# A change to a kernel

A Trainium2 kernel in raw Bass for eight cores. Each change is traced through the code before it is run; then its result is given, and at the end why.

## The inputs

From the reference program:

~~~python
D_MODEL = 2048
BATCH = 4
SEQ = 2048
DEPTH = 2
DEC_BATCH = 32
DEC_SEQ = 8
PAST_LEN = 16384
N_A_LAYERS = DEPTH // 2
N_B_LAYERS = DEPTH - N_A_LAYERS
GLA_HEADS = 4
GLA_KEY_DIM = D_MODEL // 2
GLA_VALUE_DIM = D_MODEL
GLA_DK = GLA_KEY_DIM // GLA_HEADS
GLA_DV = GLA_VALUE_DIM // GLA_HEADS
GLA_GATE_RANK = 16
GLA_GATE_TEMP = 16.0
GLA_CHUNK = 64
SWA_HEAD_DIM = 64
SWA_HEADS = D_MODEL // SWA_HEAD_DIM
SWA_KV_HEADS = 4
SWA_WIDTH = SWA_HEADS * SWA_HEAD_DIM
WINDOW = 128
ATTN_BLOCK = WINDOW
RMS_EPS = 1e-6
def setup_inputs(seed: int = 0) -> dict:
    key = jax.random.key(seed)
    ks = jax.random.split(key, 20)
    f32 = jnp.float32
    D = D_MODEL
    n_in_a = 2 * GLA_KEY_DIM + 2 * GLA_VALUE_DIM + GLA_GATE_RANK
    win_rows = min(WINDOW, PAST_LEN)
    nrm = lambda k_, shp, sc: jax.random.normal(k_, shp, f32) * sc
    return {
        'x_prompt': nrm(ks[0], (BATCH, SEQ, D), 1.0),
        'x_sample': nrm(ks[1], (DEC_BATCH, DEC_SEQ, D), 1.0),
        'state_gla': nrm(ks[2], (N_A_LAYERS, DEC_BATCH, GLA_HEADS, GLA_DK, GLA_DV), 0.3),
        'cache_k_win': nrm(ks[3], (DEC_BATCH, win_rows, SWA_KV_HEADS, SWA_HEAD_DIM), 1.0),
        'cache_v_win': nrm(ks[4], (DEC_BATCH, win_rows, SWA_KV_HEADS, SWA_HEAD_DIM), 1.0),
        'g_norm_a': 1.0 + nrm(ks[5], (N_A_LAYERS, D), 0.02),
        'w_in_a': nrm(ks[6], (N_A_LAYERS, D, n_in_a), D ** -0.5),
        'w_gate_up': nrm(ks[7], (N_A_LAYERS, GLA_GATE_RANK, GLA_KEY_DIM), GLA_GATE_RANK ** -0.5),
        'b_gate': nrm(ks[8], (N_A_LAYERS, GLA_KEY_DIM), 0.1),
        'g_onorm_a': 1.0 + nrm(ks[9], (N_A_LAYERS, GLA_VALUE_DIM), 0.02),
        'w_out_a': nrm(ks[10], (N_A_LAYERS, GLA_VALUE_DIM, D), GLA_VALUE_DIM ** -0.5),
        'g_norm_kv': 1.0 + nrm(ks[11], (D,), 0.02),
        'w_kv': nrm(ks[12], (D, 2 * SWA_KV_HEADS * SWA_HEAD_DIM), D ** -0.5),
        'g_norm_b': 1.0 + nrm(ks[13], (N_B_LAYERS, D), 0.02),
        'w_in_b': nrm(ks[14], (N_B_LAYERS, D, 2 * SWA_WIDTH), D ** -0.5),
        'sinks': nrm(ks[15], (N_B_LAYERS, SWA_HEADS), 1.0),
        'w_out_b': nrm(ks[16], (N_B_LAYERS, SWA_WIDTH, D), SWA_WIDTH ** -0.5),
        'g_final': 1.0 + nrm(ks[17], (D,), 0.02),
    }
~~~

## The kernel

This version passes the check below. Parts that the changes do not touch are left out, as marked.

~~~python
import numpy as np
from contextlib import ExitStack
import concourse.bass as bass
import concourse.mybir as mybir
from concourse.bass_utils import run_bass_kernel_spmd
F32 = mybir.dt.float32
BF16 = mybir.dt.bfloat16
AF = mybir.ActivationFunctionType
ALU = mybir.AluOpType
AX = mybir.AxisListType
D = 2048
NEG = -30000.0
EPS = 1e-6
# ... lines 14 to 23 left out
        self.t = st.enter_context(nc.sbuf_tensor("arena", [128, nbytes // 2], BF16))
        self.lo = 0
        self.hi = nbytes
    def at(self, off, shape, dt):
        esz = 4 if dt == F32 else 2
        n = _prod(shape[1:]) * esz
        assert off % 4 == 0 and off + n <= self.n, (off, n, self.n)
        a = self.t[:, off // 2:(off + n) // 2]
        if dt != BF16:
            a = a.bitcast(dt)
        if len(shape) == 3:
            a = a.rearrange("p (a b) -> p a b", b=shape[2])
        elif len(shape) == 4:
            a = a.rearrange("p (a b c) -> p a b c", b=shape[2], c=shape[3])
        return a
    def setrange(self, lo, hi):
        self.lo, self.hi = lo, hi
    def alloc(self, shape, dt):
        esz = 4 if dt == F32 else 2
        n = (_prod(shape[1:]) * esz + 63) // 64 * 64
        assert self.lo + n <= self.hi, ("arena overflow", self.lo, n, self.hi)
        a = self.at(self.lo, shape, dt)
        self.lo += n
        return a
# ... lines 48 to 55 left out
    def done(self, name, *key, by=1):
        n = self.count[name] = self.count.get(name, 0) + by
        k = (name,) + key
        if not self.live:
            assert k not in self.value, k
            self.value[k] = n
            return None, by
        assert self.value[k] == n, k
        return self._sem(name), by
    def dma(self, name, *key):
        return self.done(name, *key, by=16)
    def at(self, name, *key):
        if not self.live:
            return None, 0
        return self._sem(name), self.value[(name,) + key]
# ... lines 71 to 79 left out
def build_program():
    nc = bass.Bass("TRN2", target_bir_lowering=False)
    def din(name, shape, dt=F32):
        return nc.dram_tensor(name, list(shape), dt, kind="ExternalInput").ap()
    def dout(name, shape, dt=F32):
        return nc.dram_tensor(name, list(shape), dt, kind="ExternalOutput").ap()
    xw = din("xw", [2048, D]); xs = din("xs", [32, D])
    st_in = din("st_in", [4, 4, 256, 512])
# ... lines 88 to 99 stand in the diff
    kwin_o = dout("kwin", [128, 256]); vwin_o = dout("vwin", [128, 256])
    kwins_o = dout("kwin_s", [4, 128, 256]); vwins_o = dout("vwin_s", [4, 128, 256])
    h1s = nc.dram_tensor("h1s", [1056, D], F32).ap()
    with ExitStack() as st:
        S = Signals(nc, st)
        done, dma, at = S.done, S.dma, S.at
# ... lines 106 to 113 stand in the diff
        gvec = sbt("gvec", [128, 3, 16], F32)
        sinkT = sbt("sinkT", [128, 16], F32); pmask = sbt("pmask", [128, 1], F32); es = sbt("es", [128, 16], F32); epm = sbt("epm", [128, 1], F32)
        ones = sbt("ones", [128, 2, 64], BF16)
        wglow_f = sbt("wglow_f", [128, 16, 16], F32); wglow = sbt("wglow", [128, 16, 16], BF16)
        rs0 = sbt("rs0", [128, 8], F32); rs1 = sbt("rs1", [128, 10], F32)
        rs2 = sbt("rs2", [128, 10], F32); rs3 = sbt("rs3", [128, 9], F32)
        ss0 = sbt("ss0", [128, 8], F32); ss1 = sbt("ss1", [128, 10], F32)
        ss2 = sbt("ss2", [128, 10, 4], F32); ss3 = sbt("ss3", [128, 9, 4], F32)
        ARENA = (nc.sbuf_bytes_remaining - 1024) // 64 * 64
        A = Arena(nc, st, ARENA)
        psum = [st.enter_context(nc.psum_tensor(f"ps{i}", [128, 512], F32)) for i in range(8)]
        psb = [p[:].bitcast(BF16) for p in psum]
# ... lines 126 to 144 stand in the diff
        qTm = A.alloc([128, 4, 2, 32], BF16)
        klTs = A.alloc([128, 2, 32], BF16)
# ... lines 147 to 149 left out
        sso = [A.alloc([128, 10], F32) for _ in range(2)]
        rst = [A.alloc([128, 10], F32) for _ in range(2)]
        G0 = A.lo
        gq = A.alloc([128, 2, 1184], F32)
# ... lines 154 to 164 stand in the diff
        kT = A.at(R2, [128, 4, 1184], BF16)
        vt = A.at(R2 + 9472, [128, 10, 4, 64], BF16)
        kTc = A.at(R3, [128, 4, 512], BF16)
# ... lines 168 to 201 left out
        def slotT(i):
            return 32 if i == 9 else 128
        def xrows(i):
            return xs if i == 9 else xw[(7 + i) * 128:(8 + i) * 128, :]
        PLOADS = [(p, xw[p * 128:(p + 1) * 128, :], 128) for p in range(7)]
# ... lines 207 to 218 stand in the diff
            WL.append((("r", h), [(w_in_a[:, 4096 + 512 * h:4096 + 512 * (h + 1)], 0)], ("r", h, 9)))
# ... lines 220 to 227 left out
        WN = {name: n for n, (name, _, _) in enumerate(WL)}
        def wtile(*name):
            return wbuf[WN[name] % 2]
        def on_act(n):
            return n % 2 == 1
        def side(n):
            return "A" if on_act(n) else "D"
        BANK = {}
        HCHUNKS = [(0, 384), (384, 384), (768, 288)]
# ... lines 237 to 246 left out
        def tensor(e):
            nbank = {"proj": 0, "tr": 0}
            freed = {b: None for b in range(8)}
            def pick(kind, *key):
                nbank[kind] += 1
                BANK[key] = b = {"proj": (0, 1), "tr": (2, 3)}[kind][nbank[kind] % 2]
                if freed[b]:
                    e.wait_ge(*at(*freed[b]))
                return b
            def take(b, *key):
                BANK[key] = b
                if freed[b]:
                    e.wait_ge(*at(*freed[b]))
                return b
            def project(b, xTt, c0, T, wt, wc, nco, *key):
                for k in range(15):
                    e.matmul(psum[b][:T, 0:nco], lhsT=xTt[:, k, c0:c0 + T], rhs=wt[:, k, wc:wc + nco], start=k == 0, stop=False)
                e.matmul(psum[b][:T, 0:nco], lhsT=xTt[:, 15, c0:c0 + T], rhs=wt[:, 15, wc:wc + nco], start=False, stop=True).then_inc(*done(*key))
            def transposes(b, pv, src, n, T, *key):
# ... lines 266 to 331 stand in the diff
                    for i in CTILES[c]:
                        e.wait_ge(*at("glow", "m", i))
                b = take((5, 7, 4)[c], "lg", h, dc, c)
                e.matmul(psum[b][:, 0:n], lhsT=wgu[:, h * 256 + dc * 128:h * 256 + (dc + 1) * 128], rhs=glowT[0:16, c0:c0 + n], start=True, stop=True).then_inc(*done("lg", h, dc, c))
# ... lines 336 to 427 left out
            def recurrence(h):
                e.wait_ge(*at(f"w{WN['r', h] % 2}", "r", h))
                for i, T in MS:
                    b = pick("proj", "r", h, i)
                    project(b, xT, i * 128, T, wtile("r", h), 0, 512, "r", h, i)
                    freed[b] = ("srt", h, i)
                    if i == 0:
# ... lines 435 to 447 stand in the diff
                recurrence(h)
# ... lines 449 to 585 left out
                    OB(blk, s, T)
# ... lines 587 to 654 stand in the diff
                    e.wait_ge(*at("lg", h, dc, c))
                    act(gq[:, dc, c0:c0 + n], psum[BANK["lg", h, dc, c]][:, 0:n], AF.Exp, scale=-1.0, bias=nbn[:, 2 * h + dc:2 * h + dc + 1]).then_inc(*done("nle", h, dc, c))
# ... lines 657 to 660 left out
                def gates(dc):
# ... lines 662 to 666 left out
                    act(gk[:, dc, :], gk[:, dc, :], AF.Exp, scale=1.0 / 16).then_inc(*done("ek", h, dc))
                if h:
                    e.wait_ge(*at("Ss", h - 1, 3, 1))
                    e.wait_ge(*at("T", h - 1, 8, 1))
# ... lines 671 to 678 stand in the diff
                L(0)
# ... lines 680 to 697 left out
            def recurrence(h):
# ... lines 699 to 731 left out
                act(rst[h % 2][:], rst[h % 2][:], AF.Exp, scale=-0.5).then_inc(*done("ro", h))
            def norm2(slot):
                T = slotT(slot)
                e.wait_ge(*at("ss1", slot))
# ... lines 736 to 745 stand in the diff
                recurrence(h)
# ... lines 747 to 840 left out
            for blk in range(1, 4):
                for s, T in HS:
                    SQ3(blk, s, T)
                    if blk == 3:
# ... lines 845 to 847 left out
                        act(rs3[:T, s:s + 1], rs3[:T, s:s + 1], AF.Exp, scale=-0.5).then_inc(*done("rs3", s))
        def vector(e):
            def tt(out, in0, in1, op):
# ... lines 851 to 905 stand in the diff
                    e.wait_ge(*at("p", h, i))
                    e.tensor_scalar(out=v_s[:T, i, :], in0=v_s[:T, i, :], scalar1=rst[h % 2][:T, i:i + 1], scalar2=None, op0=ALU.mult).then_inc(*done("og", h, i))
# ... lines 908 to 916 left out
                    e.tensor_tensor_scan(out=gk[:, dc, :], data0=maskc[:, :], data1=gq[:, dc, :], initial=0.0, op0=ALU.mult, op1=ALU.add).then_inc(*done("cum", h, dc))
# ... lines 918 to 929 left out
            def queries_keys(h):
                def mask(c):
                    b = BANK["sc", h, c]
                    e.wait_ge(*at("sc", h, c))
# ... lines 934 to 940 stand in the diff
                    e.wait_ge(*at("ebl", h, dc))
                    bb = ebl[:, dc, 9:13].unsqueeze(2).broadcast_to([128, 4, 8])
                    tt(els[:, dc, :].rearrange("p (a b) -> p a b", b=8), gk[:, dc, 1152:1184].rearrange("p (a b) -> p a b", b=8), bb, ALU.mult).then_inc(*done("els", h, dc))
# ... lines 944 to 964 left out
            def recurrence(h):
                for i, T in MS:
# ... lines 967 to 977 left out
                    tt(v_s[:T, i, :], psum[BANK["o", h, i]][:T, :], srt[i % 2][:T, :], ALU.mult).then_inc(*done("p", h, i))
                    if 4 <= i < 8:
                        j = i - 4
                        for dc in range(2):
# ... lines 982 to 991 stand in the diff
                recurrence(h)
            OG(3)
            def OT(blk, slot, T):
                pv = psb[bank("htr", blk, slot)][:, 0:4 * T].rearrange("p (a b) -> p a b", b=T)
# ... lines 996 to 1015 left out
            for blk in range(4):
                for slot, T in MS:
# ... lines 1018 to 1024 left out
                    if m >= 3:
                        pb, ps = divmod(m - 3, 10)
                        e.wait_ge(*at("h1b", pb, ps))
                        if ps >= 1:
                            e.wait_ge(*at(f"h1s{m % 3}", pb, ps))
                    tt(h1p[m % 3][:T, :], psum[b][:T, :], xpc[m % 3][:T, :], ALU.add).then_inc(*done("h1p", blk, slot))
                    if m:
                        pb, ps = divmod(m - 1, 10)
                        OT(pb, ps, slotT(ps))
                    if blk == 1 and slot in (1, 3, 5, 7):
                        j = slot // 2
# ... lines 1036 to 1155 left out
        def gpsimd(e):
            def wload(name):
                n = WN[name]
                _, parts, _ = WL[n]
                wb = wbuf[n % 2]
                if n >= 2:
                    e.wait_ge(*at(*WL[n - 2][2]))
                for ap, off in parts:
                    nco = ap.shape[1]
                    src = ap.rearrange("(k p) n -> p k n", p=128)
                    for kh in range(2):
                        last = kh == 1 and off == parts[-1][1]
# ... lines 1168 to 1176 stand in the diff
                wload(("r", h))
            wload(("oa", 0))
# ... lines 1179 to 1191 left out
            for slot, T in HS:
                e.wait_ge(*at("y", slot))
                if slot < 8:
                    e.dma_start(out=y_o[slot * 128:(slot + 1) * 128, :].rearrange("p (a b) -> p a b", b=512), in_=h2[:, :, slot, :]).then_inc(*dma("yout", slot))
                else:
# ... lines 1197 to 1210 stand in the diff
                        e.wait_ge(*at(f"sS{j}", "out", h - 1))
                    e.dma_start(out=sSf[j][:], in_=st_in[j, h].rearrange("(c p) e -> p c e", p=128)).then_inc(*dma(f"sS{j}", "in", h))
# ... lines 1213 to 1280 left out
def _consts():
# ... lines 1282 to 1284 left out
    c = {}
# ... lines 1286 to 1298 stand in the diff
    c["segm"] = segm
    maskc = np.ones((128, 1184), np.float32)
# ... lines 1301 to 1312 left out
        for half in range(2):
# ... lines 1314 to 1332 left out
def kernel(x_prompt, x_sample, state_gla, cache_k_win, cache_v_win, g_norm_a, w_in_a, w_gate_up, b_gate,
# ... lines 1334 to 1337 left out
    w_in_a = f(w_in_a)[0]; w_out_a = f(w_out_a)[0]; w_kv = f(w_kv); w_in_b = f(w_in_b)[0]; w_out_b = f(w_out_b)[0]
# ... lines 1339 to 1342 left out
    pk = lambda v: np.ascontiguousarray(f(v).reshape(16, 128).T)
    gvec = np.ascontiguousarray(np.stack([pk(g_norm_a), pk(g_norm_kv), pk(g_norm_b)], axis=1))
    bc = lambda v, n: np.ascontiguousarray(np.broadcast_to(f(v).reshape(1, n), (128, n)))
# ... lines 1346 to 1355 stand in the diff
        b, half = core // 2, core % 2
        if half == 0:
# ... lines 1358 to 1378 left out
    for core in range(8):
        b, half = core // 2, core % 2
# ... lines 1381 to 1391 left out
~~~

## The check

Each version is built for the chip and then run in the instruction-level simulator with its race detector on. The run must end, and the outputs must be finite and agree with the reference within bounds. A version can fail by a data race, a semaphore race, a deadlock, NaN or inf, wrong values, a read of memory that it has not written, or a refusal by the build. The simulator fills memory that was never written with NaN and refuses most reads of bytes that still belong to an earlier tile.

## Change 1, to the kernel above

~~~diff
--- before.py
+++ after.py
@@ -88,12 +88,12 @@
     ck = din("ck", [4, 128, 256]); cv = din("cv", [4, 128, 256])
     w_in_a = din("w_in_a", [D, 6160]); w_out_a = din("w_out_a", [D, D])
     w_kv = din("w_kv", [D, 512]); w_in_b = din("w_in_b", [D, 4096]); w_out_b = din("w_out_b", [D, D])
-    wglow_d = din("wglow", [128, 16, 16]); wgu_d = din("wgu", [16, 1024]); bgate_d = din("bgate_bc", [128, 1024])
+    wglow_d = din("wglow", [128, 16, 16]); wgu_d = din("wgu", [16, 1024])
     bgT_d = din("bgT", [128, 8]); gonT_d = din("gonT", [128, 16]); maskc_d = din("maskc", [128, 1184], BF16)
     gvec_d = din("gvec", [128, 3, 16]); gfin_d = din("gfin_bc", [128, D])
     sinkT_d = din("sinkT", [128, 16]); pmask_d = din("pmask", [128, 1])
     ident_d = din("ident", [128, 128], BF16)
-    glac_d = din("glac", [128, 3, 128]); segi_d = din("segi", [128, 1]); segm_d = din("segm", [128, 4])
+    glac_d = din("glac", [128, 2, 128]); segm_d = din("segm", [128, 4])
     Ep_d = din("E_p", [4, 128, 2, 1024], BF16); Es_d = din("E_s", [4, 128, 5, 256], BF16)
     y_o = dout("y", [1024, D]); ys_o = dout("ys", [32, D])
     sfin_o = dout("sfin", [4, 256, 512]); ssamp_o = dout("ssamp", [4, 4, 256, 512])
@@ -106,8 +106,8 @@
         sbt = lambda name, shape, dt: st.enter_context(nc.sbuf_tensor("sb_" + name, shape, dt))
         wbuf = [sbt(f"wbuf{i}", [128, 16, 512], BF16) for i in range(2)]
         ident = sbt("ident", [128, 128], BF16)
-        glac = sbt("glac", [128, 3, 128], F32)
-        segi = sbt("segi", [128, 1], F32); segm = sbt("segm", [128, 4], F32)
+        glac = sbt("glac", [128, 2, 128], F32)
+        one1 = sbt("one1", [128, 1], F32); segm = sbt("segm", [128, 4], F32)
         nbg = sbt("nbg", [128, 8], F32); nbn = sbt("nbn", [128, 8], F32); gonT = sbt("gonT", [128, 16], F32)
         maskc = sbt("maskc", [128, 1184], BF16)
         wgu = sbt("wgu", [16, 1024], BF16)
@@ -126,19 +126,17 @@
         R1, R2, R3 = 0, 37888, 75776
         xT = A.at(R1, [128, 16, 1184], BF16)
         ogT = A.at(R2, [128, 16, 1184], BF16)
-        A.setrange(R2, R3)
-        xf = [A.alloc([128, D], F32) for _ in range(3)]
-        xb = [A.alloc([128, D], BF16) for _ in range(2)]
-        junk = A.alloc([128, D], BF16)
         A.setrange(R3, ARENA)
         kdn = A.alloc([128, 10, 256], BF16)
         qdT = A.alloc([128, 2, 1184], BF16)
         kdT = A.alloc([128, 2, 1184], BF16)
         scm = A.alloc([128, 10, 128], BF16)
+        P0 = A.lo
         Sf = A.alloc([128, 4, 2, 512], F32)
+        glowT = A.alloc([128, 1184], BF16)
+        P1 = A.lo
         sSf = [A.alloc([128, 2, 512], F32) for _ in range(4)]
         v_s = A.alloc([128, 10, 512], BF16)
-        glowT = A.alloc([128, 1184], BF16)
         srt = [A.alloc([128, 512], F32) for _ in range(2)]
         sqj = A.alloc([128, 512], BF16)
         Sb = [A.alloc([128, 2, 512], BF16) for _ in range(2)]
@@ -154,11 +152,21 @@
         gk = A.alloc([128, 2, 1184], F32)
         A.setrange(G0, A.lo)
         sSb = [A.alloc([128, 2, 512], BF16) for _ in range(4)]
-        A.setrange(G0, A.hi)
-        nl = [A.alloc([128, 256], F32) for _ in range(3)]
-        eb = [A.alloc([128, 256], F32) for _ in range(2)]
-        eblp = A.alloc([128, 7, 2], F32)
-        bgate = A.alloc([128, 1024], F32)
+        A.setrange(R2, R3)
+        xTp = A.alloc([128, 16, 896], BF16)
+        MT0 = A.lo
+        MT = A.alloc([128, 16, 256], BF16)
+        A.setrange(R3, P0)
+        gqp = A.alloc([128, 2, 896], F32)
+        gkp = A.alloc([128, 2, 896], F32)
+        glowTp = A.alloc([128, 896], BF16)
+        ntp = A.alloc([128, 2], F32)
+        A.setrange(P1, ARENA)
+        xf = [A.alloc([128, D], F32) for _ in range(2)] + [A.at(MT0, [128, D], F32)]
+        kdTp = A.alloc([128, 2, 896], BF16)
+        kdnp = A.alloc([128, 7, 256], BF16)
+        xbp = [A.alloc([128, D], BF16) for _ in range(7)]
+        xbm = A.alloc([128, D], BF16)
         HB0 = ARENA - 33792
         hbT = A.at(HB0, [128, 16, 1056], BF16)
         hkvT = A.at(R1, [128, 16, 1184], BF16)
@@ -207,12 +215,17 @@
         MLOADS = [(i, xrows(i), slotT(i)) for i in range(10)]
         MS = [(i, slotT(i)) for i in range(10)]
         HS = [(i, 32 if i == 8 else 128) for i in range(9)]
+        PCHUNKS = [(0, 512), (512, 384)]
+        PTILES = [(0, 1, 2, 3), (4, 5, 6)]
+        XF = {("p", t): f"xf{t % 3}" for t in range(7)} | {("m", n): f"xf{n % 2}" for n in range(10)}
         CHUNKS = [(0, 384), (384, 384), (768, 416)]
         CTILES = [(0, 1, 2), (3, 4, 5), (6, 7, 8, 9)]
         WL = []
-        for h in range(4):
-            WL.append((("k", h), [(w_in_a[:, 1024 + 256 * h:1024 + 256 * (h + 1)], 0)], ("kp", h, 6)))
-            WL.append((("vp", h), [(w_in_a[:, 2048 + 512 * h:2048 + 512 * (h + 1)], 0)], ("vp", h, 6)))
+        for kind, h in (("k", 0), ("k", 1), ("vp", 0), ("k", 2), ("vp", 1), ("k", 3), ("vp", 2), ("vp", 3)):
+            if kind == "k":
+                WL.append((("k", h), [(w_in_a[:, 1024 + 256 * h:1024 + 256 * (h + 1)], 0)], ("pkt", h, 1, 1)))
+            else:
+                WL.append((("vp", h), [(w_in_a[:, 2048 + 512 * h:2048 + 512 * (h + 1)], 0)], ("ps", h, 1)))
         for h in range(4):
             WL.append((("v", h), [(w_in_a[:, 2048 + 512 * h:2048 + 512 * (h + 1)], 0)], ("pv", h, 9)))
             WL.append((("qk", h), [(w_in_a[:, 256 * h:256 * (h + 1)], 0), (w_in_a[:, 1024 + 256 * h:1024 + 256 * (h + 1)], 256)], ("qk", h, 2, 3)))
@@ -266,66 +279,78 @@
                 for j in range(n - 1):
                     e.transpose(out=pv[:, j, :], in_=src(j), identity=ident[:T, :T])
                 e.transpose(out=pv[:, n - 1, :], in_=src(n - 1), identity=ident[:T, :T]).then_inc(*done(*key))
-            def load_x(ph, loads, n0):
-                def glow(slot, T):
-                    c0 = slot * 128
-                    e.wait_ge(*at("xT", ph, slot, 1))
-                    b = take(4 + slot % 2, "glowmm", ph, slot)
+            def XTR(ph, slot, T, src):
+                e.wait_ge(*at("xb" + side(slot), ph, slot))
+                for half in range(2):
+                    b = pick("tr", "xtr", ph, slot, half)
+                    pv = psb[b][:, 0:8 * T].rearrange("p (a b) -> p a b", b=T)
+                    transposes(b, pv, lambda j: src[:T, (half * 8 + j) * 128:(half * 8 + j + 1) * 128], 8, T, "xtr", ph, slot, half)
+                    freed[b] = ("xT", ph, slot, half)
+            def GLOW(ph, slot, T, cols):
+                c0 = slot * 128
+                e.wait_ge(*at("xT", ph, slot, 1))
+                b = take(6 + slot % 2, "glowmm", ph, slot)
+                for k in range(15):
+                    e.matmul(psum[b][0:16, 0:T], lhsT=wglow[:, k, :], rhs=cols[:, k, c0:c0 + T], start=k == 0, stop=False)
+                e.matmul(psum[b][0:16, 0:T], lhsT=wglow[:, 15, :], rhs=cols[:, 15, c0:c0 + T], start=False, stop=True).then_inc(*done("glowmm", ph, slot))
+                freed[b] = ("glow", ph, slot)
+            def XU(n):
+                if n < 10:
+                    XTR("m", n, slotT(n), xbm)
+                if 1 <= n <= 10:
+                    GLOW("m", n - 1, slotT(n - 1), xT)
+            def PLG(h):
+                for dc in range(2):
+                    for c, (c0, n) in enumerate(PCHUNKS):
+                        b = take(6 + c, "plg", h, dc, c)
+                        if h == 0 and dc == 0:
+                            for t in PTILES[c]:
+                                e.wait_ge(*at("glow", "p", t))
+                        e.matmul(psum[b][:, 0:n], lhsT=wgu[:, h * 256 + dc * 128:h * 256 + (dc + 1) * 128], rhs=glowTp[0:16, c0:c0 + n],
+                                 start=True, stop=True).then_inc(*done("plg", h, dc, c))
+                        freed[b] = ("pnle", h, dc, c)
+            def PKT(h):
+                wt = wtile("k", h)
+                e.wait_ge(*at(f"w{WN['k', h] % 2}", "k", h))
+                for c, (c0, n) in enumerate(PCHUNKS):
+                    for dc in range(2):
+                        b = take((0, 1, 4, 5)[2 * c + dc], "pkt", h, c, dc)
+                        for k in range(15):
+                            e.matmul(psum[b][:, 0:n], lhsT=wt[:, k, dc * 128:(dc + 1) * 128], rhs=xTp[:, k, c0:c0 + n], start=k == 0, stop=False)
+                        e.matmul(psum[b][:, 0:n], lhsT=wt[:, 15, dc * 128:(dc + 1) * 128], rhs=xTp[:, 15, c0:c0 + n], start=False, stop=True).then_inc(*done("pkt", h, c, dc))
+                        freed[b] = ("pkd", h, c, dc)
+            def PKN(h):
+                for c in range(2):
+                    e.wait_ge(*at("pkd", h, c, 1))
+                    b = pick("tr", "pkn", h, c)
+                    for i, t in enumerate(PTILES[c]):
+                        for dc in range(2):
+                            mm = e.transpose(out=psb[b][:, i * 256 + dc * 128:i * 256 + (dc + 1) * 128], in_=kdTp[:, dc, t * 128:(t + 1) * 128], identity=ident[:, :])
+                    mm.then_inc(*done("pkn", h, c))
+                    freed[b] = ("kdnp", h, c)
+            def PM(h):
+                for q in range(8):
+                    b = take((4, 5, 0, 1)[q % 4], "pm", h, q)
+                    if q == 0:
+                        e.wait_ge(*at("kdnp", h, 0))
+                        e.wait_ge(*at("kdnp", h, 1))
+                    for j in range(2):
+                        c0 = (2 * q + j) * 128
+                        for t in range(7):
+                            mm = e.matmul(psum[b][:, j * 256:(j + 1) * 256], lhsT=xbp[t][:, c0:c0 + 128], rhs=kdnp[:, t, :], start=t == 0, stop=t == 6)
+                    mm.then_inc(*done("pm", h, q))
+                    freed[b] = ("MT", h, q)
+            def PS(h):
+                wt = wtile("vp", h)
+                e.wait_ge(*at(f"w{WN['vp', h] % 2}", "vp", h))
+                for dc in range(2):
+                    b = take(4 + dc, "ps", h, dc)
                     for k in range(15):
-                        e.matmul(psum[b][0:16, 0:T], lhsT=wglow[:, k, :], rhs=xT[:, k, c0:c0 + T], start=k == 0, stop=False)
-                    e.matmul(psum[b][0:16, 0:T], lhsT=wglow[:, 15, :], rhs=xT[:, 15, c0:c0 + T], start=False, stop=True).then_inc(*done("glowmm", ph, slot))
-                    freed[b] = ("glow", ph, slot)
-                for n, (slot, rows, T) in enumerate(loads):
-                    for half in range(2):
-                        if half == 0:
-                            e.wait_ge(*at("xb", ph, slot))
-                        b = pick("tr", "xtr", ph, slot, half)
-                        pv = psb[b][:, 0:8 * T].rearrange("p (a b) -> p a b", b=T)
-                        transposes(b, pv, lambda j: xb[(n0 + n) % 2][:T, (half * 8 + j) * 128:(half * 8 + j + 1) * 128], 8, T, "xtr", ph, slot, half)
-                        freed[b] = ("xT", ph, slot, half)
-                    if n:
-                        glow(*loads[n - 1][::2])
-                glow(*loads[-1][::2])
-            def prefix(h):
-                def G1(i):
-                    e.wait_ge(*at("glow", "p", i))
-                    b = take(4 + i % 2, "lg", "p", h, i)
-                    e.matmul(psum[b][:, 0:256], lhsT=glowT[0:16, i * 128:(i + 1) * 128], rhs=wgu[:, h * 256:(h + 1) * 256], start=True, stop=True).then_inc(*done("lg", "p", h, i))
-                    freed[b] = ("nlr", "p", h, i)
-                def G2(i):
-                    gi, bg = i % 3, 4 + i % 2
-                    e.wait_ge(*at("nl", "p", h, i))
-                    b = take(6 + i % 2, "cum", "p", h, i)
-                    e.matmul(psum[b][:, 0:256], lhsT=glac[:, 1, :], rhs=nl[gi][:, :], start=True, stop=True).then_inc(*done("cum", "p", h, i))
-                    freed[b] = ("eb", "p", h, i)
-                    e.matmul(psum[bg][:, 256:257], lhsT=nl[gi][:, 0:128], rhs=segi[:, 0:1], start=True, stop=True)
-                    e.matmul(psum[bg][:, 257:258], lhsT=nl[gi][:, 128:256], rhs=segi[:, 0:1], start=True, stop=True).then_inc(*done("seg", "p", h, i))
-                    freed[bg] = ("eb", "p", h, i)
-                G1(0)
-                G1(1)
-                G2(0)
-                for i in range(7):
-                    if i + 2 < 7:
-                        G1(i + 2)
-                    if i + 1 < 7:
-                        G2(i + 1)
-                    if i == 0:
-                        e.wait_ge(*at(f"w{WN['k', h] % 2}", "k", h))
-                    b = pick("proj", "kp", h, i)
-                    project(b, xT, i * 128, 128, wtile("k", h), 0, 256, "kp", h, i)
-                    freed[b] = ("kl", h, i)
-                e.wait_ge(*at(f"w{WN['vp', h] % 2}", "vp", h))
-                for i in range(7):
-                    b = pick("proj", "vp", h, i)
-                    project(b, xT, i * 128, 128, wtile("vp", h), 0, 512, "vp", h, i)
-                    freed[b] = ("vp" + side(i), h, i)
-                for i in range(7):
-                    e.wait_ge(*at("vp" + side(i), h, i))
-                    e.wait_ge(*at("kl", h, i))
-                    for dc in range(2):
-                        b = take((7, 5)[dc], "su", "p", h, i, dc)
-                        e.matmul(psum[b][:, :], lhsT=kdn[:, i, dc * 128:(dc + 1) * 128], rhs=v_s[:, i, :], start=True, stop=True).then_inc(*done("su", "p", h, i, dc))
-                        freed[b] = ("Sf", "p", h, i, dc)
+                        if dc == 0 and k % 2 == 0:
+                            e.wait_ge(*at("MT", h, k // 2))
+                        e.matmul(psum[b][:, :], lhsT=MT[:, k, dc * 128:(dc + 1) * 128], rhs=wt[:, k, :], start=k == 0, stop=False)
+                    e.matmul(psum[b][:, :], lhsT=MT[:, 15, dc * 128:(dc + 1) * 128], rhs=wt[:, 15, :], start=False, stop=True).then_inc(*done("ps", h, dc))
+                    freed[b] = ("Sp", h, dc)
             def LG(h, dc, c):
                 c0, n = CHUNKS[c]
                 if h == 0 and dc == 0:
@@ -435,13 +460,28 @@
                         KN(h, 2)
                         SC(h, 2)
                     ST(h, i)
-            e.wait_ge(*at("cst", "last"))
+            e.wait_ge(*at("cst", "first"))
             e.wait_ge(*at("wglow",))
+            for t in range(7):
+                XTR("p", t, 128, xbp[t])
+                if t:
+                    GLOW("p", t - 1, 128, xTp)
+            GLOW("p", 6, 128, xTp)
             e.wait_ge(*at("wgu",))
-            load_x("p", PLOADS, 0)
+            PLG(0)
+            PKT(0)
+            PLG(1)
             for h in range(4):
-                prefix(h)
-            load_x("m", MLOADS, 7)
+                PKN(h)
+                XU(3 * h)
+                if h < 3:
+                    PKT(h + 1)
+                if h < 2:
+                    PLG(h + 2)
+                XU(3 * h + 1)
+                PM(h)
+                XU(3 * h + 2)
+                PS(h)
             for h in range(4):
                 values(h)
                 queries_keys(h)
@@ -587,68 +627,58 @@
         def scalar(e):
             def act(out, in_, func, **kw):
                 return e.activation(out=out, in_=in_, func=func, **kw)
-            consts = ((ident, ident_d), (wglow_f, wglow_d), (gvec, gvec_d), (glac, glac_d), (segi, segi_d), (maskc, maskc_d),
-                      (nbg, bgT_d), (gonT, gonT_d), (segm, segm_d), (sinkT, sinkT_d), (pmask, pmask_d), (bgate, bgate_d))
-            for n, (dst, src) in enumerate(consts):
-                e.dma_start(out=dst[:], in_=src).then_inc(*dma("cst", "last" if n == len(consts) - 1 else n))
+            for n, (dst, src) in enumerate(((ident, ident_d), (gvec, gvec_d), (wglow_f, wglow_d), (nbg, bgT_d))):
+                e.dma_start(out=dst[:], in_=src).then_inc(*dma("cst", "first" if n == 3 else n))
             e.wait_ge(*at("ss0",))
-            def load_x(ph, loads, n0, ss, rs):
-                def glow(slot, T):
-                    e.wait_ge(*at("glowmm", ph, slot))
-                    if ph == "m" and slot < 7:
-                        e.wait_ge(*at("lg", "p", 3, slot))
-                    act(glowT[0:16, slot * 128:slot * 128 + T], psum[4 + slot % 2][0:16, 0:T], AF.Copy).then_inc(*done("glow", ph, slot))
-                prev = ("p", 6)
-                for n, (slot, rows, T) in enumerate(loads):
-                    f = (n0 + n) % 3
-                    e.wait_ge(*at(f"xf{f}", ph, slot))
-                    if n0 + n:
-                        e.wait_ge(*at("ss", *prev))
-                    act(junk[:T, :], xf[f][:T, :], AF.Square, accum_out=ss[:T, slot:slot + 1]).then_inc(*done("ss", ph, slot))
-                    e.wait_ge(*at("ss", ph, slot))
-                    act(rs[:T, slot:slot + 1], ss[:T, slot:slot + 1], AF.Ln, scale=1.0 / D, bias=EPS).then_inc(*done("rsl", ph, slot))
-                    e.wait_ge(*at("rsl", ph, slot))
-                    act(rs[:T, slot:slot + 1], rs[:T, slot:slot + 1], AF.Exp, scale=-0.5).then_inc(*done("rs", ph, slot))
-                    if n >= 2:
-                        glow(*loads[n - 2][::2])
-                    prev = (ph, slot)
-                glow(*loads[-2][::2])
-                glow(*loads[-1][::2])
-            def prefix(h):
-                def G1(i):
-                    gi = i % 3
-                    e.wait_ge(*at("nlr", "p", h, i))
-                    act(nl[gi][:, :], nl[gi][:, :], AF.Exp, scale=-1.0).then_inc(*done("nle", "p", h, i))
-                    e.wait_ge(*at("nle", "p", h, i))
-                    act(nl[gi][:, :], nl[gi][:, :], AF.Ln, bias=1.0).then_inc(*done("nl", "p", h, i))
-                def G2(i):
-                    e.wait_ge(*at("cum", "p", h, i))
-                    if i >= 2:
-                        e.wait_ge(*at("kl", h, i - 2))
-                    elif i == 0 and h > 0:
-                        e.wait_ge(*at("Sf", "p", h - 1, 6, 1))
-                    act(eb[i % 2][:, :], psum[6 + i % 2][:, 0:256], AF.Exp)
-                    e.wait_ge(*at("seg", "p", h, i))
-                    act(eblp[:, i, :], psum[4 + i % 2][:, 256:258], AF.Exp).then_inc(*done("eb", "p", h, i))
-                G1(0)
-                G1(1)
-                G2(0)
-                for i in range(7):
-                    if i + 2 < 7:
-                        G1(i + 2)
-                    if i + 1 < 7:
-                        G2(i + 1)
-                for i in range(7):
-                    if on_act(i):
-                        e.wait_ge(*at("vp", h, i))
-                        if h > 0:
-                            e.wait_ge(*at("su", "p", h - 1, 6, 1))
-                        act(v_s[:, i, :], psum[BANK["vp", h, i]][:, :], AF.Copy).then_inc(*done("vpA", h, i))
+            def SQ(ph, slot, T, src, dst, ss, rs):
+                e.wait_ge(*at(XF[ph, slot], ph, slot))
+                if ph == "m":
+                    e.wait_ge(*(at("xtr", "m", slot - 1, 1) if slot else at("xbD", "p", 6)))
+                act(dst[:T, :], src[:T, :], AF.Square, accum_out=ss[:T, slot:slot + 1]).then_inc(*done("ss", ph, slot))
+                e.wait_ge(*at("ss", ph, slot))
+                act(rs[:T, slot:slot + 1], ss[:T, slot:slot + 1], AF.Ln, scale=1.0 / D, bias=EPS).then_inc(*done("rsl", ph, slot))
+                e.wait_ge(*at("rsl", ph, slot))
+                act(rs[:T, slot:slot + 1], rs[:T, slot:slot + 1], AF.Exp, scale=-0.5).then_inc(*done("rs", ph, slot))
+                if on_act(slot):
+                    e.wait_ge(*at("rs", ph, slot))
+                    act(dst[:T, :], src[:T, :], AF.Copy, scale=rs[:T, slot:slot + 1]).then_inc(*done("xbA", ph, slot))
+            def SQM(n):
+                if n < 10:
+                    SQ("m", n, slotT(n), xf[n % 2], xbm, ss1, rs1)
+            def glow(ph, slot, T, out):
+                e.wait_ge(*at("glowmm", ph, slot))
+                act(out[0:16, slot * 128:slot * 128 + T], psum[6 + slot % 2][0:16, 0:T], AF.Copy).then_inc(*done("glow", ph, slot))
+            def glow_m(n):
+                if 0 <= n < 10:
+                    glow("m", n, slotT(n), glowT)
+            def PE_(h):
+                for dc in range(2):
+                    for c, (c0, n) in enumerate(PCHUNKS):
+                        e.wait_ge(*at("plg", h, dc, c))
+                        if h and c == 0:
+                            e.wait_ge(*at("pcum", h - 1, dc))
+                        act(gqp[:, dc, c0:c0 + n], psum[6 + c][:, 0:n], AF.Exp, scale=-1.0, bias=nbn[:, 2 * h + dc:2 * h + dc + 1]).then_inc(*done("pnle", h, dc, c))
+                    e.wait_ge(*at("pnle", h, dc, 1))
+                    act(gqp[:, dc, :], gqp[:, dc, :], AF.Ln, bias=1.0).then_inc(*done("pnl", h, dc))
+            def PEL(h):
+                for dc in range(2):
+                    e.wait_ge(*at("pcum", h, dc))
+                    act(ntp[:, dc:dc + 1], gkp[:, dc, 895:896], AF.Copy, scale=-1.0 / 16).then_inc(*done("pnt", h, dc))
+                    e.wait_ge(*at("pnt", h, dc))
+                    act(gkp[:, dc, :], gkp[:, dc, :], AF.Exp, scale=1.0 / 16, bias=ntp[:, dc:dc + 1]).then_inc(*done("pel", h, dc))
+            def PKN(h):
+                for c, nt in ((0, 4), (1, 3)):
+                    e.wait_ge(*at("pkn", h, c))
+                    act(kdnp[:, 4 * c:4 * c + nt, :], psb[BANK["pkn", h, c]][:, 0:256 * nt].rearrange("p (a b) -> p a b", b=256), AF.Copy).then_inc(*done("kdnp", h, c))
+            def PS(h):
+                for dc in range(2):
+                    e.wait_ge(*at("ps", h, dc))
+                    act(Sf[:, h, dc, :], psum[4 + dc][:, :], AF.Copy).then_inc(*done("Sp", h, dc))
             def values(h):
                 def V(i):
                     T = slotT(i)
                     e.wait_ge(*at("pv", h, i))
-                    e.wait_ge(*(at("rtr", h - 1, i) if h else at("su", "p", 3, 6, 1)))
+                    e.wait_ge(*(at("rtr", h - 1, i) if h else at("ps", 3, 1)))
                     act(v_s[:T, i, :], psum[BANK["v", h, i]][:T, :], AF.Copy).then_inc(*done("v", h, i))
                 def E(dc, c):
                     c0, n = CHUNKS[c]
@@ -671,8 +701,8 @@
                     e.wait_ge(*at("Sfin", h - 1, 1))
                     e.wait_ge(*at("o", h - 1, 9))
                 else:
-                    e.wait_ge(*at("Sf", "p", 3, 6, 1))
-                    e.wait_ge(*at("nbn",))
+                    e.wait_ge(*at("Sp", 3, 1))
+                    e.wait_ge(*at("z0"))
                 V(0)
                 for c in range(3):
                     E(0, c)
@@ -736,10 +766,33 @@
                 act(rs2[:T, slot:slot + 1], ss1[:T, slot:slot + 1], AF.Ln, scale=1.0 / D, bias=EPS).then_inc(*done("rs2l", slot))
                 e.wait_ge(*at("rs2l", slot))
                 act(rs2[:T, slot:slot + 1], rs2[:T, slot:slot + 1], AF.Exp, scale=-0.5).then_inc(*done("rs2", slot))
-            load_x("p", PLOADS, 0, ss0, rs0)
+            for t in range(7):
+                SQ("p", t, 128, xf[t % 3], xbp[t], ss0, rs0)
+                if t >= 2:
+                    glow("p", t - 2, 128, glowTp)
+            glow("p", 5, 128, glowTp)
+            glow("p", 6, 128, glowTp)
+            for n, (dst, src) in enumerate(((maskc, maskc_d), (glac, glac_d), (gonT, gonT_d), (segm, segm_d), (sinkT, sinkT_d), (pmask, pmask_d))):
+                e.dma_start(out=dst[:], in_=src).then_inc(*dma("cst2", "last" if n == 5 else n))
+            e.wait_ge(*at("nbn",))
+            PE_(0)
+            PEL(0)
+            SQM(0)
+            PE_(1)
+            PEL(1)
             for h in range(4):
-                prefix(h)
-            load_x("m", MLOADS, 7, ss1, rs1)
+                PKN(h)
+                SQM(3 * h + 1)
+                glow_m(3 * h - 1)
+                if h < 2:
+                    PE_(h + 2)
+                SQM(3 * h + 2)
+                glow_m(3 * h)
+                if h < 2:
+                    PEL(h + 2)
+                SQM(3 * h + 3)
+                glow_m(3 * h + 1)
+                PS(h)
             for h in range(4):
                 values(h)
                 keys(h)
@@ -851,55 +904,46 @@
                 return e.tensor_tensor(out=out, in0=in0, in1=in1, op=op)
             def stt(out, in0, scalar, in1, op0, op1):
                 return e.scalar_tensor_tensor(out=out, in0=in0, scalar=scalar, in1=in1, op0=op0, op1=op1)
-            e.memset(Sf[:], 0.0)
-            e.memset(qTm[:], 0.0)
-            for t in (ss0, ss1, ss2, ss3, sso[0]):
+            e.memset(one1[:], 1.0)
+            for t in (ss0, ss1, ss2):
                 e.memset(t[:], 0.0)
-            e.memset(sso[1][:], 0.0).then_inc(*done("ss0"))
-            e.wait_ge(*at("cst", "last"))
+            e.memset(ss3[:], 0.0).then_inc(*done("ss0"))
+            e.wait_ge(*at("cst", "first"))
             e.tensor_scalar(out=nbn[:], in0=nbg[:], scalar1=-1.0, scalar2=None, op0=ALU.mult).then_inc(*done("nbn"))
             e.tensor_copy(out=wglow[:], in_=wglow_f[:]).then_inc(*done("wglow"))
-            def load_x(ph, loads, n0, rs):
-                def XT(slot, T):
-                    for half in range(2):
-                        b = BANK["xtr", ph, slot, half]
-                        pv = psb[b][:, 0:8 * T].rearrange("p (a b) -> p a b", b=T)
-                        e.wait_ge(*at("xtr", ph, slot, half))
-                        gb = gvec[:, 0, half * 8:(half + 1) * 8].unsqueeze(2).broadcast_to([128, 8, T])
-                        tt(xT[:, half * 8:(half + 1) * 8, slot * 128:slot * 128 + T], pv, gb, ALU.mult).then_inc(*done("xT", ph, slot, half))
-                for n, (slot, rows, T) in enumerate(loads):
+            e.wait_ge(*at("ss0",))
+            def scale(ph, slot, T, src, dst, rs):
+                if not on_act(slot):
                     e.wait_ge(*at("rs", ph, slot))
-                    if n >= 2:
-                        e.wait_ge(*at("xtr", ph, loads[n - 2][0], 1))
-                    e.tensor_scalar(out=xb[(n0 + n) % 2][:T, :], in0=xf[(n0 + n) % 3][:T, :], scalar1=rs[:T, slot:slot + 1], scalar2=None,
-                                    op0=ALU.mult).then_inc(*done("xb", ph, slot))
-                    if n:
-                        XT(*loads[n - 1][::2])
-                XT(*loads[-1][::2])
-            def prefix(h):
-                def G1(i):
-                    e.wait_ge(*at("lg", "p", h, i))
-                    if i >= 3:
-                        e.wait_ge(*at("seg", "p", h, i - 3))
-                    tt(nl[i % 3][:, :], psum[4 + i % 2][:, 0:256], bgate[:, h * 256:(h + 1) * 256], ALU.add).then_inc(*done("nlr", "p", h, i))
-                G1(0)
-                G1(1)
-                for i in range(7):
-                    if i + 2 < 7:
-                        G1(i + 2)
-                    e.wait_ge(*at("kp", h, i))
-                    e.wait_ge(*at("eb", "p", h, i))
-                    tt(kdn[:, i, :], psum[BANK["kp", h, i]][:, 0:256], eb[i % 2][:, :], ALU.mult).then_inc(*done("kl", h, i))
-                for i in range(7):
-                    if not on_act(i):
-                        e.wait_ge(*at("vp", h, i))
-                        e.tensor_copy(out=v_s[:, i, :], in_=psum[BANK["vp", h, i]][:, :]).then_inc(*done("vpD", h, i))
-                for i in range(7):
+                    e.tensor_scalar(out=dst[:T, :], in0=src[:T, :], scalar1=rs[:T, slot:slot + 1], scalar2=None, op0=ALU.mult).then_inc(*done("xbD", ph, slot))
+            def scale_m(n):
+                if n < 10:
+                    scale("m", n, slotT(n), xf[n % 2], xbm, rs1)
+            def XT(ph, slot, T, cols):
+                for half in range(2):
+                    pv = psb[BANK["xtr", ph, slot, half]][:, 0:8 * T].rearrange("p (a b) -> p a b", b=T)
+                    e.wait_ge(*at("xtr", ph, slot, half))
+                    gb = gvec[:, 0, half * 8:(half + 1) * 8].unsqueeze(2).broadcast_to([128, 8, T])
+                    tt(cols[:, half * 8:(half + 1) * 8, slot * 128:slot * 128 + T], pv, gb, ALU.mult).then_inc(*done("xT", ph, slot, half))
+            def XT_m(n):
+                if n < 10:
+                    XT("m", n, slotT(n), xT)
+            def pscan(h, dc):
+                e.wait_ge(*at("pnl", h, dc))
+                if h:
+                    e.wait_ge(*at("pkd", h - 1, 1, 1))
+                e.tensor_tensor_scan(out=gkp[:, dc, :], data0=one1[:, 0:1].broadcast_to([128, 896]), data1=gqp[:, dc, :], initial=0.0,
+                                     op0=ALU.mult, op1=ALU.add).then_inc(*done("pcum", h, dc))
+            def pkd(h):
+                for c, (c0, n) in enumerate(PCHUNKS):
                     for dc in range(2):
-                        e.wait_ge(*at("su", "p", h, i, dc))
-                        if i > 0:
-                            e.wait_ge(*at("Sf", "p", h, i - 1, dc))
-                        stt(Sf[:, h, dc, :], Sf[:, h, dc, :], eblp[:, i, dc:dc + 1], psum[(7, 5)[dc]][:, :], ALU.mult, ALU.add).then_inc(*done("Sf", "p", h, i, dc))
+                        e.wait_ge(*at("pkt", h, c, dc))
+                        e.wait_ge(*at("pel", h, dc))
+                        tt(kdTp[:, dc, c0:c0 + n], psum[BANK["pkt", h, c, dc]][:, 0:n], gkp[:, dc, c0:c0 + n], ALU.mult).then_inc(*done("pkd", h, c, dc))
+            def MTe(h, q):
+                e.wait_ge(*at("pm", h, q))
+                gb = gvec[:, 0, 2 * q:2 * q + 2].unsqueeze(2).broadcast_to([128, 2, 256])
+                tt(MT[:, 2 * q:2 * q + 2, :], psum[BANK["pm", h, q]][:, :].rearrange("p (a b) -> p a b", b=256), gb, ALU.mult).then_inc(*done("MT", h, q))
             def OG(h):
                 e.wait_ge(*at("ro", h))
                 for i, T in MS:
@@ -934,7 +978,7 @@
                     mb = glac[:, 0, :].unsqueeze(1).broadcast_to([128, 3, 128])
                     ins = tt(scm[:, 3 * c:3 * c + 3, :], psum[b][:, 0:384].rearrange("p (a b) -> p a b", b=128), mb, ALU.mult)
                     if c == 2:
-                        ins = tt(scm[0:32, 9, 0:32], psum[b][0:32, 384:416], glac[0:32, 2, 0:32], ALU.mult)
+                        ins = tt(scm[0:32, 9, 0:32], psum[b][0:32, 384:416], glac[0:32, 1, 0:32], ALU.mult)
                     ins.then_inc(*done("scm", h, c))
                 for dc in range(2):
                     e.wait_ge(*at("ek", h, dc))
@@ -982,10 +1026,34 @@
                             e.wait_ge(*at("sus", h, j, dc))
                             e.wait_ge(*at("sSb", h, j))
                             stt(sSf[j][:, dc, :], sSf[j][:, dc, :], ebl[:, dc, 9 + j:10 + j], psum[(7, 5)[dc]][:, :], ALU.mult, ALU.add).then_inc(*done("Ss", h, j, dc))
-            load_x("p", PLOADS, 0, rs0)
+            for t in range(7):
+                scale("p", t, 128, xf[t % 3], xbp[t], rs0)
+                if t:
+                    XT("p", t - 1, 128, xTp)
+            XT("p", 6, 128, xTp)
+            pscan(0, 0)
+            pscan(0, 1)
+            pkd(0)
+            scale_m(0)
+            pscan(1, 0)
+            pscan(1, 1)
             for h in range(4):
-                prefix(h)
-            load_x("m", MLOADS, 7, rs1)
+                XT_m(3 * h)
+                scale_m(3 * h + 1)
+                if h < 3:
+                    pkd(h + 1)
+                XT_m(3 * h + 1)
+                scale_m(3 * h + 2)
+                for q in range(8):
+                    MTe(h, q)
+                    if h < 2 and q in (1, 3):
+                        pscan(h + 2, q // 2)
+                XT_m(3 * h + 2)
+                scale_m(3 * h + 3)
+            e.wait_ge(*at("cst2", "last"))
+            e.memset(qTm[:], 0.0)
+            e.memset(sso[0][:], 0.0)
+            e.memset(sso[1][:], 0.0).then_inc(*done("z0"))
             for h in range(4):
                 values(h)
                 queries_keys(h)
@@ -1168,9 +1236,16 @@
                         e.dma_start(out=wb[:, kh * 8:(kh + 1) * 8, off:off + nco], in_=src[:, kh * 8:(kh + 1) * 8, :]).then_inc(
                             *dma(f"w{n % 2}", *name, *(() if last else (off, kh))))
             e.dma_start(out=wgu[:], in_=wgu_d).then_inc(*dma("wgu"))
-            for h in range(4):
-                wload(("k", h))
-                wload(("vp", h))
+            e.wait_ge(*at(XF["p", 3], "p", 3))
+            wload(("k", 0))
+            e.wait_ge(*at(XF["p", 6], "p", 6))
+            wload(("k", 1))
+            wload(("vp", 0))
+            wload(("k", 2))
+            wload(("vp", 1))
+            wload(("k", 3))
+            wload(("vp", 2))
+            wload(("vp", 3))
             for h in range(4):
                 wload(("v", h))
                 wload(("qk", h))
@@ -1197,14 +1272,16 @@
                     e.dma_start(out=ys_o.rearrange("p (a b) -> p a b", b=512), in_=h2[:32, :, slot, :]).then_inc(*dma("yout", slot))
             e.wait_ge(*at("yout", 8))
         def sync(e):
-            prev = {0: None, 1: None, 2: None}
-            for ph, loads, n0 in (("p", PLOADS, 0), ("m", MLOADS, 7)):
-                for n, (slot, rows, T) in enumerate(loads):
-                    f = (n0 + n) % 3
-                    if prev[f]:
-                        e.wait_ge(*at("xb", *prev[f]))
-                    e.dma_start(out=xf[f][:T, :], in_=rows).then_inc(*dma(f"xf{f}", ph, slot))
-                    prev[f] = (ph, slot)
+            for t, rows, T in PLOADS:
+                if t >= 3:
+                    e.wait_ge(*at("xb" + side(t - 3), "p", t - 3))
+                e.dma_start(out=xf[t % 3][:], in_=rows).then_inc(*dma(XF["p", t], "p", t))
+            for n, rows, T in MLOADS:
+                ph, u = ("m", n - 2) if n >= 2 else ("p", (6, 4)[n])
+                e.wait_ge(*at("xb" + side(u), ph, u))
+                e.dma_start(out=xf[n % 2][:T, :], in_=rows).then_inc(*dma(XF["m", n], "m", n))
+            e.wait_ge(*at("xbD", "m", 8))
+            e.wait_ge(*at("xbA", "m", 9))
             for h in range(4):
                 for j in range(4):
                     if h:
@@ -1286,13 +1363,11 @@
     c["ident"] = np.eye(128, dtype=np.float32).astype(ml_dtypes.bfloat16)
     s = np.arange(128)[:, None]
     t = np.arange(128)[None, :]
-    glac = np.zeros((128, 3, 128), np.float32)
+    glac = np.zeros((128, 2, 128), np.float32)
     glac[:, 0, :] = np.where(s <= t, 1.0, 0.0)
-    glac[:, 1, :] = np.where(s > t, -1.0 / 16, 0.0)
     same = (s // 8 == t // 8) & (s < 32) & (t < 32)
-    glac[:, 2, :] = np.where(same & (s <= t), 1.0, 0.0)
+    glac[:, 1, :] = np.where(same & (s <= t), 1.0, 0.0)
     c["glac"] = glac
-    c["segi"] = np.full((128, 1), -1.0 / 16, np.float32)
     segm = np.zeros((128, 4), np.float32)
     for r in range(32):
         segm[r, r // 8] = 1.0
@@ -1346,10 +1421,10 @@
     shared = dict(
         w_in_a=w_in_a, w_out_a=w_out_a, w_kv=w_kv, w_in_b=w_in_b, w_out_b=w_out_b,
         wglow=np.ascontiguousarray(w_in_a[:, 6144:6160].reshape(16, 128, 16).transpose(1, 0, 2)),
-        wgu=f(w_gate_up)[0], bgate_bc=bc(b_gate, 1024), gvec=gvec, gonT=pk(g_onorm_a), maskc=c["maskc"],
+        wgu=f(w_gate_up)[0], gvec=gvec, gonT=pk(g_onorm_a), maskc=c["maskc"],
         bgT=np.ascontiguousarray(f(b_gate).reshape(8, 128).T),
         gfin_bc=bc(g_final, 2048), sinkT=np.ascontiguousarray(np.repeat(f(sinks).reshape(16, 2).T, 64, axis=0)),
-        ident=c["ident"], glac=c["glac"], segi=c["segi"], segm=c["segm"], E_p=c["E_p"], E_s=c["E_s"],
+        ident=c["ident"], glac=c["glac"], segm=c["segm"], E_p=c["E_p"], E_s=c["E_s"],
     )
     in_maps = []
     for core in range(8):
~~~

### Trace

**Step 1. The diff, hunk by hunk.**
- - Inputs: `bgate_bc` and `segi` are dropped, and `glac` shrinks from 3 planes to 2; in SBUF, `one1` is added.
- Arena: marks `P0` and `P1` are added. `glowT` moves. `xTp`, `MT`, `gqp`, `gkp`, `glowTp`, `ntp`, `xf`, `kdTp`, `kdnp`, `xbp` and `xbm` are overlaid. `xb`, `junk`, `nl`, `eb`, `eblp` and `bgate` go.
- Tables: `PCHUNKS`, `PTILES` and `XF` are added. The first eight `WL` entries are reordered with new release keys.
- - Tensor: `XTR`, `GLOW`, `XU`, `PLG` (banks 6, 7), `PKT` (0, 1, 4, 5), `PKN` (2, 3), `PM` (4, 5, 0, 1) and `PS` (4, 5) replace `load_x` and `prefix`.
- Scalar: the constants split into `cst` and `cst2`. `SQ`, `glow`, `PE_`, `PEL`, `PKN` and `PS` are added, and the `values(0)` waits become `Sp` and `z0`.
- Vector: memsets are moved. `scale`, `XT`, `pscan`, `pkd` and `MTe` are added, and `glac` plane 2 becomes plane 1.
- gpsimd: weight loads are reordered. sync: the `xf` loads and the state loads get new waits.
- Host: `_consts` and `shared` follow.

**Step 2. Space.** R3 = 75776. `kdn` 5120, `qdT` 4736, `kdT` 4736 and `scm` 2560 put P0 at 92928. `Sf` 16384 and `glowT` 2368 put P1 at 111680. The R3..P0 overlay takes 7168+7168+1792+64 = 16192 of 17152. R2 takes 28672+8192 = 36864 of 37888. From P1: 16384+3584+3584+28672+4096 = 56320, ending at 168000. The fixed tensors sum to about 41256 bytes: `wbuf` 32768, `maskc` 2368, `wgu` 2048, `glac` 1024, `wglow_f` 1024, the rest small. Of 212992 usable bytes, less 1024, about 170700 remain, so the end lies some 2.6 KB below. The main layout reaches 167360 plus the unseen lines 147-149 in the same arena.

**Step 3. The algebra.** `gqp` becomes softplus of the negated logit, and `gkp` its running sum. `PEL` gives exp((cum_t − cum_T)/16), the decay after token t, as the removed `s > t` mask gave. `PM` forms xbᵀ·kd over 7 tiles, `MTe` applies the norm gain per row of c, and `PS` multiplies by W_v. Since v = (xb·g)W_v, Sf equals the old recurrence. The exponent is never positive, so nothing overflows. `PS` overwrites all of `Sf`, so the removed memset is not missed.

**Step 4. PSUM groups in `PM`.** Two groups share a bank at columns 0-255 and 256-511. Does the second `start=t == 0` harm the first? The Trainium skill's PSUM page says the clear covers bits, not data, over the whole bank. The j=0 group has already stopped after t=6, so its sums stand.

**Step 5. Weight order.** Indices 0..7 are k0,k1,vp0,k2,vp1,k3,vp2,vp3, alternating buffers 0,1. vp0 waits `pkt 0,1,1`, k2 waits `pkt 1,1,1`, vp1 waits `ps 0,1`, k3 waits `pkt 2,1,1`, vp2 waits `ps 1,1`, vp3 waits `pkt 3,1,1`. gpsimd issues the same order. Each key is the last matmul reading that weight, and each is issued earlier on the tensor queue than the matmul needing the new load.

**Step 6. Deadlock, first trips.** `XTR(t)` needs `xb t`, produced by scalar (odd t) or vector (even t) before either engine waits on tile t's transposes. Scalar's `glow(t-2)` waits on `GLOW(t-2)`, issued after `XTR(t-1)`, whose input is already queued. Tensor `PLG(0)` needs the glow copies and `pnle`. `PLG(1)` dc=1 needs `PE_(1)`, which sits after `PEL(0)` and `SQM(0)`. `PEL(0)` needs `pcum 0`, and `SQM(0)` needs only `xf0` and `xbD p 6`. Vector's `pkd(0)` needs `PKT(0)`, already issued. No cycle.

**Step 7. Deadlock, loop trips.** h=0: `PKN(0)` needs `pkd 0`. `XU(0)` then reuses the transpose banks after `kdnp`, which scalar reaches after `PEL(1)`. `PLG(2)` dc=1 waits `pnle 2,0`; scalar reaches `PE_(2)` after `SQM(1)`, which waits `xtr m 0 1`, issued already. `GLOW m 0` takes bank 6 after `pnle 2,1,0`. `PM(0)` takes bank 4 after `pkd 1,1,0`; that needs `pel 1`, finished before scalar's loop. `MTe` with `pscan(2)` needs `pnl 2`, already made, so `PEL(2)` completes. h=1: `PLG(3)` takes bank 6 after `glow m 2`; scalar executes that after `SQM(4)`, which waits `xtr m 3 1` from `XU(3)`, earlier. h=3: `XU(9)` transposes the 32-row slot, `XU(10)` does only its glow, and `XU(11)` does nothing. Scalar's matching calls are `glow_m(8)` and `glow_m(9)`, and the guards `n < 10` drop the rest. All trips end.

**Step 8. Reuse inside the prefix.** Could `pkd(h+1)` overwrite `kdTp` while `PKN(h)` reads it? It waits `pkt h+1`, issued after `PKN(h)`, and the TensorE page says matmuls complete in program order. The same order covers `kdnp` (`PKN(h+1)` after `PM(h)`) and `MT` (`PM(h+1)` after `PS(h)`). `gqp` is held by `pcum h-1`, `gkp` by `pkd h-1,1,1`, and `xbm` by `xtr m slot-1`. `xf[2]` shares bytes with `MT`; its last reader is tile 5, which precedes the whole `pkd` to `pm` chain that `MTe` waits for.

**Step 9. Handover to the main phase.** `sSf` covers exactly `xf0` and `xf1`; sync waits `xbD m 8` and `xbA m 9`, the last use of each. `v_s` at 128064 covers `kdTp`, `kdnp` and the front of `xbp`, but scalar waits `ps 3,1`. `qTm` at 147520 lies on `xbp[3]`; its memset follows `MTe(3, 7)`, which waited on the last `PM`. `gk` reaches into `xbm`, but its scan follows scalar work after `Sp 3,1`. Banks 4, 5 and 7 go to `LG` through `freed` (`Sp`, `Sp`, `glow m 9`).

**Step 10. Moved constants.** Tensor needs only `ident`, `wglow` and `wgu`, each waited. `cst first` is 64 after four DMAs and `cst2 last` is 96 after six, both full totals; the DMA page warns that when two DMAs in flight share one semaphore, a smaller count can pass before a given one has fully landed. Vector waits `cst2` before main use of `maskc` and `glac`. Scalar is held by `z0`, which follows that wait. The `glac` index matches the host's plane 1. Readers of `sinkT` and `pmask` are in left-out lines.

**Step 11. Semaphores and operands.** `xb` was split into `xbA` and `xbD`, so each counter has one incrementing engine. Each `xf` load waits for the use of its predecessor. The scan's broadcast `one1` is written by vector before its `ss0` wait. `pkd` and `MTe` each take one PSUM input. The bf16 outputs go to SBUF, and 512 fp32 columns fit a bank.

**Step 12. Weighing.** No fault follows from the printed lines. The riskiest new access is main-phase data laid over `xbp`, `kdTp` and `xbm`; it is closed by `at("ps", 3, 1)`, `at("Sp", 3, 1)` and vector's `pm` wait. Remaining doubt lies in left-out lines that may name removed signals. A pass is forecast.

Verdict before the run: it passes the check (chance of passing: 82 in 100).

### Result

The version failed with a data race.

~~~text
RaceCondition: Single-core race (core 0)
READ(arena) without proper synchronization with prior op WRITE(arena) which is DVE instruction #460, but this READ is only synchronized with DVE instructions through #457.
Prior Instruction I-12489 : DVE TensorTensor out=[dt.bfloat16@arena_set+68384:[[85152, 128], [1056, 4], [1, 128]]] in=[dt.bfloat16@ps3_set:[[1024, 128], [1, 512]], dt.float32@sb_gvec_set+32:[[48, 128], [1, 4], [0, 128]]] op=AluOpType.mult  update:S[hT]++1
Current Instruction I-5092 :  PE Matmult out=[dt.bfloat16@ps2_set+256:[[1024, 128], [1, 128]]] in=[dt.bfloat16@sb_ident_set:[[128, 128], [1, 128]], dt.bfloat16@arena_set+68384:[[85152, 128], [1, 128]]] start_tensor_calc=True stop_tensor_calc=True is_transpose=True tile_size=(128, 128) tile_position=(0, 0) 
~~~

## Trying a fix

The PE transpose reads arena element 68384. With 85152 elements per row, `ARENA` is 170304 bytes and `HB0` 136512, element 68256. The DVE write #460 starts at 68384, column 128 of `hbT`. Moving `glowT` ahead of `sSf` pushed `v_s` up 2368 bytes, to 128064..138304. Its tile 8 starts at element 68128, and chunk 2 at 68384, matching output offset 256 in ps2. Likely these are head 3's transposes, interleaved with the output projection; DVE is ordered only through #457. Formerly `v_s` ended at 135936, below `HB0`. Step 9 checked the prefix, not `hbT`. The repair restores the main addresses, `sSf` included, yet keeps `glowT` clear of prefix scratch. Splitting that scratch around `glowT` does both; a wait would serialize the interleaving.

~~~diff
--- before.py
+++ after.py
@@ -134,8 +134,10 @@
         P0 = A.lo
         Sf = A.alloc([128, 4, 2, 512], F32)
-        glowT = A.alloc([128, 1184], BF16)
         P1 = A.lo
         sSf = [A.alloc([128, 2, 512], F32) for _ in range(4)]
         v_s = A.alloc([128, 10, 512], BF16)
+        PG0 = A.lo
+        glowT = A.alloc([128, 1184], BF16)
+        PG1 = A.lo
         srt = [A.alloc([128, 512], F32) for _ in range(2)]
         sqj = A.alloc([128, 512], BF16)
@@ -162,9 +164,11 @@
         glowTp = A.alloc([128, 896], BF16)
         ntp = A.alloc([128, 2], F32)
-        A.setrange(P1, ARENA)
+        A.setrange(P1, PG0)
         xf = [A.alloc([128, D], F32) for _ in range(2)] + [A.at(MT0, [128, D], F32)]
+        xbp = [A.alloc([128, D], BF16) for _ in range(2)]
+        A.setrange(PG1, ARENA)
         kdTp = A.alloc([128, 2, 896], BF16)
         kdnp = A.alloc([128, 7, 256], BF16)
-        xbp = [A.alloc([128, D], BF16) for _ in range(7)]
+        xbp += [A.alloc([128, D], BF16) for _ in range(5)]
         xbm = A.alloc([128, D], BF16)
         HB0 = ARENA - 33792
~~~

`v_s` again ends at 135936, 576 bytes below `HB0`. Prefix scratch takes 24576 of 26624 bytes before `glowT`, and 31744 from 138304, ending at 170048 of 170304. `xf0` and `xf1` still cover `sSf` exactly. The other scratch stays closed by `ps 3,1`, `Sp 3,1` and vector's `pm` wait. The risks are a left-out early load near the arena's top, a left-out writer of `Sb`, and a second fault hidden by this one. Chance of passing: 84 in 100.

The patched version passed the check.

The patched version passes in the simulator and was not run on a chip. The patch cures the overlap, adds no wait and keeps the new prefix; it gives up `glowT` ahead of `sSf` and one unbroken scratch block. 256 bytes stay free above the prefix scratch. "A wait would serialize the interleaving" guesses at left-out lines and was not tested. The message's address is that of tile 8, chunk 2 of `v_s`; that the transpose belongs to head 3 is inferred, since its lines are left out.

## Why change 1 failed

The rule is that of the race detector: a read must be ordered against each write to the same bytes, and two buffers that share bytes need either disjoint lifetimes that an enforced order guarantees or disjoint addresses. The Trainium skill's architecture page calls unsynchronised access to one memory a real hazard, so a chip could transpose overwritten values.

Before the change the addresses alone protected these lines: `v_s` ended below `hbT`, so no wait between them was needed. Only `glowT`, by then dead, lay across the start of `hbT`.

The trace in hindsight. Step 9 went wrong. It followed `v_s` back to `kdTp`, `kdnp` and `xbp`, but never forward to `hbT = A.at(HB0, [128, 16, 1056], BF16)`, printed in the hunk that lays out that scratch. The handover out of the main phase was assumed unchanged.

Step 2 held what was needed: with its ARENA of about 170700, `HB0` is about 136900, still below 138304. Its remaining figure is slightly high; the message gives 170304, so the 168000 end leaves 2304 bytes, not 2.6 KB.

With `glac` 512 bytes larger, the older ARENA was likely 169792 and `HB0` 136000, so 64 bytes separated `v_s` from `hbT`. Moving `glowT` used that gap up. On the vector queue `OG(3)` is followed by the `OT` loop, and no printed wait there names `rtr` of head 3. The patched version restores the gap, now 576 bytes.

Step 12 therefore ranked the wrong accesses as riskiest. Its sentence that no fault follows from the printed lines overlooked the overlap of `v_s` and `hbT`, which those lines show.

To carry over. When a change reorders allocations in a hand-laid arena, recompute the byte range of every buffer that shifted and compare it with later fixed-offset overlays such as `hbT`, as well as with the buffers that came before it.
